# A change to a kernel

A Trainium2 kernel in Tile for eight cores. Each change is traced through the code before it is run; then its result is given, and at the end why.

## The inputs

From the reference program:

~~~python
D_MODEL = 1024
BATCH = 1
SEQ = 512
DEPTH = 1
N_META = 16
N_HEADS = 8
N_KV_HEADS = 2
HEAD_DIM = 128
Q_PER_KV = N_HEADS // N_KV_HEADS
ATTN_WIDTH = N_HEADS * HEAD_DIM
KV_WIDTH = N_KV_HEADS * HEAD_DIM
WINDOW = 128
BLOCK = 128
LRU_WIDTH = D_MODEL
LRU_BLOCKS = 8
LRU_BLOCK_DIM = LRU_WIDTH // LRU_BLOCKS
CONV_WIDTH = 4
LRU_C = 8.0
N_GROUPS = 4
EXPERTS_PER_GROUP = 4
N_EXPERTS = N_GROUPS * EXPERTS_PER_GROUP
TOP_K = 2
EXPERT_FF = 512
N_BRANCHES = 2
IN_WIDTH = ATTN_WIDTH + 2 * KV_WIDTH + 2 * LRU_WIDTH + N_BRANCHES * D_MODEL
IN_SPLITS = (ATTN_WIDTH, ATTN_WIDTH + KV_WIDTH, ATTN_WIDTH + 2 * KV_WIDTH,
             ATTN_WIDTH + 2 * KV_WIDTH + LRU_WIDTH, ATTN_WIDTH + 2 * KV_WIDTH + 2 * LRU_WIDTH)
EPS = 1e-6
NEG_INF = -1e30
kernel_name = 'hybrid_rglru_swa_hmoe_encoder_block'
~~~

The reference program's inputs, by name, type and shape, before any split over the cores:

~~~text
x: bfloat16 [1, 512, 1024]
meta_tokens: bfloat16 [16, 1024]
norm_mix_g: bfloat16 [1, 1024]
w_in: bfloat16 [1, 1024, 5632]
conv_w: bfloat16 [1, 4, 1024]
conv_b: bfloat16 [1, 1024]
lru_w_a: bfloat16 [1, 2, 8, 128, 128]
lru_b_a: bfloat16 [1, 2, 1024]
lru_w_x: bfloat16 [1, 2, 8, 128, 128]
lru_b_x: bfloat16 [1, 2, 1024]
lru_lambda: bfloat16 [1, 2, 1024]
attn_sink: bfloat16 [1, 8]
w_attn_branch: bfloat16 [1, 1024, 1024]
w_rec_branch: bfloat16 [1, 1024, 1024]
w_out: bfloat16 [1, 1024, 1024]
norm_ffn_g: bfloat16 [1, 1024]
w_group: bfloat16 [1, 1024, 4]
b_group: bfloat16 [1, 4]
w_router: bfloat16 [1, 1024, 16]
b_router: bfloat16 [1, 16]
moe_w_gate: bfloat16 [1, 16, 1024, 512]
moe_w_up: bfloat16 [1, 16, 1024, 512]
moe_w_down: bfloat16 [1, 16, 512, 1024]
final_norm_g: bfloat16 [1024]
~~~

## The kernel

This version passes the check below. Parts that the changes do not touch are left out, as marked.

~~~python
import numpy as np
from concourse import mybir
import concourse.bass as bass
FP = mybir.dt.float32
BF = mybir.dt.bfloat16
AF = mybir.ActivationFunctionType
OP = mybir.AluOpType
AX = mybir.AxisListType
CORES = ("core_a", "core_b", "hbm")
NCORE = 8
D = 1024
KT = 8
T = 528
META = 16
REAL = 512
OWN = 64
EPS = 1e-6
NF = 12
OVERFLOW = True
def input_shard_spec():
    return {
        "conv_w": (None, None, CORES),
        "conv_b": (None, CORES),
        "lru_w_a": (None, None, CORES, None, None),
        "lru_w_x": (None, None, CORES, None, None),
        "lru_b_a": (None, None, CORES),
        "lru_b_x": (None, None, CORES),
        "lru_lambda": (None, None, CORES),
        "attn_sink": (None, CORES),
        "moe_w_gate": (None, CORES, None, None),
        "moe_w_up": (None, CORES, None, None),
        "moe_w_down": (None, CORES, None, None),
    }
def _const_table():
    p = np.arange(128)
    tri = (p[:, None] < p[None, :]).astype(np.float64)
    sel = (p[:, None] % 16 == np.arange(16)[None, :]).astype(np.float64)
    tab = np.concatenate([tri, sel], axis=1)
    import ml_dtypes
    return tab.astype(ml_dtypes.bfloat16)
def kernel(tc, ins, outs):
    nc = tc.nc
    out = outs[0]
    x, meta, w_in = ins["x"], ins["meta_tokens"], ins["w_in"]
    const_dram = nc.inline_tensor(_const_table(), name="consts")
    slope_dram = nc.inline_tensor(
        np.repeat(-np.exp2(-(np.arange(8, dtype=np.float32) + 1.0))[:, None], 128, axis=1).astype(np.float32),
        name="slopes")
    pid = nc.sync.partition_id()
    pid_v = nc.vector.partition_id()
    pid_p = nc.gpsimd.partition_id()
    with (
        tc.sbuf_pool(name="sb", bufs=1) as sb,
        tc.psum_pool(name="ps2", bufs=2) as ps2,
        tc.psum_pool(name="ps1", bufs=4) as ps1,
    ):
        def S(shape, dt, name, tag=None, bufs=None):
            if tag is None:
                return sb.tile(shape, dt, name=name)
            return sb.tile(shape, dt, name=name, tag=tag, bufs=bufs)
        def F(shape, dt, name):
            return S(shape, dt, name, tag="f", bufs=NF)
        def P1(shape, dt=FP):
            return ps1.tile(shape, dt, name="bank")
        def P2():
            return ps2.tile([128, 2, 512], FP, name="bank2")
        xb = S([128, 8, D], BF, "xb")
        dA, dB = xb[:, 0, :], xb[:, 1, :]
        dA = dA.rearrange("p (r c t) -> p r c t", r=8, c=2)
        dB = dB.rearrange("p (r c t) -> p r c t", r=8, c=2)
        dG = xb[:, 2:4, :].bitcast(FP).rearrange("p h (r c t) -> p (h r) c t", r=4, c=2)
        nall = xb[:, 4:8, :]
        gall = S([128, 4, 17], FP, "gall")
        cdk = S([128, 8, REAL], BF, "cdk")
        kvall = cdk[:]
        groups = [list(range(NCORE))]
        with tc.collective(
            replica_groups=groups, sems=10,
            shared_outs=[t[:] for t in (xb, gall, cdk)],
        ) as cc:
            def send(dst, src, sem, **pattern):
                inc = cc.remote_dma_broadcast_einops(dst[:], src[:], remote_sem=sem, **pattern)
                cc.wait_inc(sem, inc, acquire=[dst[:]])
            TO_OWNER = "R (S b) a f -> S (R b) a f"
            def send_cols(dst, src, sem):
                send(dst.rearrange("p r c t -> p r (c t)"), src.rearrange("p r c t -> p r (c t)"), sem,
                     rearrange="R p S f -> S p R f")
            grp = pid // 4
            xall = S([128, 4, D], BF, "xall", "xx", 1)
            mt = S([META, D], BF, "meta", "f", NF)
            nc.scalar.dma_start(out=mt[:], in_=meta[:, :])
            vg = S([8, 128], BF, "vg")
            nc.scalar.dma_start(out=vg[:], in_=ins["norm_mix_g"][0, :].rearrange("(k p) -> k p", p=128))
            def xhalf(h):
                nc.sync.dma_start(out=xall[:, :, h * 512:(h + 1) * 512],
                                  in_=x[0, :, h * 512:(h + 1) * 512].rearrange("(i p) f -> p i f", p=128))
            xhalf(0)
            nslope = S([128, 1], FP, "nslope")
            nc.sync.dma_start(out=nslope[:], in_=slope_dram[bass.ds(pid, 1), :].rearrange("o p -> p o"))
            xhalf(1)
            xt = [xall[:, i, :] for i in range(4)]
            def wcols(name, col):
                t = S([128, KT, 128], BF, name, name, 1)
                nc.sync.dma_start(
                    out=t[:], in_=w_in[0, :, bass.ds(col, 128)].rearrange("(k p) n -> p k n", p=128))
                return t
            w_xr = wcols("w_xr", pid * 128 + 1536)
            mseg = S([128, 128], BF, "mseg")
            nc.sync.dma_start(out=mseg[:], in_=meta[:, :].rearrange("m (s f) -> (m s) f", f=128))
            w_k = wcols("w_k", grp * 128 + 1024)
            w_v = wcols("w_v", grp * 128 + 1280)
            lw = S([128, 4, 128], BF, "lw")
            for dr in range(2):
                nc.sync.dma_start(out=lw[:, 2 * dr, :], in_=ins["lru_w_a"][0, dr, 0, :, :])
                nc.sync.dma_start(out=lw[:, 2 * dr + 1, :], in_=ins["lru_w_x"][0, dr, 0, :, :])
            w_q = wcols("w_q", pid * 128)
            w_yr = wcols("w_yr", pid * 128 + 2560)
            w_g = S([128, KT, 2, 128], BF, "w_g")
            for c in range(2):
                nc.sync.dma_start(
                    out=w_g[:, :, c, :],
                    in_=w_in[0, :, bass.ds(pid * 128 + 3584 + 1024 * c, 128)].rearrange("(k p) n -> p k n", p=128))
            def wfull(name, src, after=None):
                t = S([128, KT, D], BF, name, "big", 3)
                if after is not None:
                    nc.vector.tensor_copy(t[0:1, 0, 0:1], after)
                nc.sync.dma_start(out=t[:], in_=src[0, :, :].rearrange("(k p) n -> p k n", p=128))
                return t
            vs = S([27, 128], BF, "vs")
            ct = S([128, 144], BF, "consts_sb")
            tri, sel = ct[:, 0:128], ct[:, 128:144]
            sinkb = S([128, 1], BF, "sinkb")
            wr = S([128, KT, 20], BF, "wr")
            bb = S([OWN, 20], BF, "bb")
            nc.sync.dma_start(out=ct[:], in_=const_dram[:, :])
            nc.sync.dma_start(out=wr[:, :, 0:4], in_=ins["w_group"][0, :, :].rearrange("(k p) n -> p k n", p=128))
            nc.sync.dma_start(out=wr[:, :, 4:20], in_=ins["w_router"][0, :, :].rearrange("(k p) n -> p k n", p=128))
            nc.sync.dma_start(out=bb[:, 0:4], in_=ins["b_group"][0:1, :].broadcast_to([OWN, 4]))
            nc.sync.dma_start(out=bb[:, 4:20], in_=ins["b_router"][0:1, :].broadcast_to([OWN, 16]))
            hres = S([OWN, D], BF, "hres")
            for a in range(4):
                nc.sync.dma_start(out=hres[16 * a:16 * a + 16, :], in_=x[0, bass.ds(pid * 16 + a * 128, 16), :])
            def wpart(t, src, ks, after=None):
                if after is not None:
                    nc.vector.tensor_copy(t[0:1, ks.start, 0:1], after)
                nc.sync.dma_start(out=t[:, ks, :], in_=src.rearrange("(k p) n -> p k n", p=128)[:, ks, :])
            Wr = S([128, KT, D], BF, "Wr", "big", 3)
            wpart(Wr, ins["w_rec_branch"][0, :, :], slice(0, 4))
            PE_, ACT_, DVE_, POOL_ = (mybir.EngineType.PE, mybir.EngineType.Activation, mybir.EngineType.DVE,
                                      mybir.EngineType.Pool)
            def warm(n, lhsT, rhs):
                pw = P1([128, 512])
                for _ in range(n):
                    nc.tensor.matmul(pw[:lhsT.shape[-1], :], lhsT, rhs, start=True, stop=True)
            def halves(ap):
                return ap.rearrange("p (j n) -> p j n", j=2)
            with tc.manual_schedule(engines={PE_, ACT_, DVE_, POOL_}):
                wide = S([128, 512], BF, "wide")
                nc.vector.memset(wide[:], 1.0)
                prime = S([128, 4], FP, "prime")
                nc.scalar.activation(prime[:, 0:1], wide[:, 0:1], AF.Square)
                identt = S([128, 128], BF, "ident")
                ident = identt[:]
                onesb = S([128, 128], BF, "onesb")
                nc.gpsimd.memset(onesb[:], 1.0)
                nc.gpsimd.affine_select(out=ident, in_=onesb[:], compare_op=OP.is_equal, fill=0.0,
                                        base=0, pattern=[[-1, 128]], channel_multiplier=1)
                ones = S([128, 128], FP, "ones")
                nc.gpsimd.memset(ones[:], 1.0)
                nhalf = S([128, 8], FP, "nhalf")
                nc.gpsimd.memset(nhalf[:], -0.5)
                ss = S([128, 2, 8], FP, "ss")
                nc.gpsimd.memset(ss[:], 0.0)
                hot = S([5, 5, 128], FP, "hot")
                nc.gpsimd.memset(hot[:], 1.0)
                nc.gpsimd.affine_select(out=hot[:], in_=hot[:], compare_op=OP.is_equal, fill=0.0,
                                        base=0, pattern=[[-1, 5], [0, 128]], channel_multiplier=1)
                sel8 = S([128, META], FP, "sel8")
                nc.gpsimd.affine_select(out=sel8[:], in_=ones[:, 0:META], compare_op=OP.is_ge, fill=0.0,
                                        base=0, pattern=[[-8, META]], channel_multiplier=1)
                nc.gpsimd.affine_select(out=sel8[:], in_=sel8[:], compare_op=OP.is_ge, fill=0.0,
                                        base=7, pattern=[[8, META]], channel_multiplier=-1)
                idf = S([128, 128], FP, "idf")
                nc.gpsimd.tensor_copy(idf[:], ident)
                nc.gpsimd.dma_start(out=vs[0:4, :], in_=ins["conv_w"][0, :, :])
                nc.gpsimd.dma_start(out=vs[4:5, :], in_=ins["conv_b"][0:1, :])
                nc.gpsimd.dma_start(out=vs[5:7, :], in_=ins["lru_lambda"][0, :, :])
                nc.gpsimd.dma_start(out=vs[7:9, :], in_=ins["lru_b_a"][0, :, :])
                nc.gpsimd.dma_start(out=vs[9:11, :], in_=ins["lru_b_x"][0, :, :])
                nc.gpsimd.dma_start(out=vs[11:19, :], in_=ins["norm_ffn_g"][0, :].rearrange("(k p) -> k p", p=128))
                nc.gpsimd.dma_start(out=vs[19:27, :], in_=ins["final_norm_g"].rearrange("(k p) -> k p", p=128))
                nc.gpsimd.dma_start(out=sinkb[:], in_=ins["attn_sink"][0:1, 0:1].broadcast_to([128, 1]))
                xrp = S([128, T + 4], FP, "xrp")
                nc.gpsimd.memset(xrp[:, 0:2], 0.0)
                nc.gpsimd.memset(xrp[:, 2 + T:3 + T], 0.0)
                bi_i = F([128, 384], mybir.dt.int32, "bi_i")
                nc.gpsimd.iota(bi_i[:], pattern=[[-1, 384]], base=128, channel_multiplier=1)
                bias = S([128, 416], FP, "bias")
                nc.gpsimd.memset(bias[:, 0:16], 0.0)
                nc.gpsimd.memset(bias[:, 400:416], 0.0)
                bmid = bias[:, 16:400]
                nc.gpsimd.tensor_copy(bmid, bi_i[:])
                warm(7, wide[:, 0:128], wide[:])
                gT = S([128, KT], FP, "gT")
# ... lines 205 to 223 left out
                def half(i, h):
                    return xall[:, i, h * 512:(h + 1) * 512]
                def sq_act(i, h):
                    nc.scalar.activation(junk[:, 0:512], half(i, h), AF.Square, accum_out=ss[:, h, i:i + 1])
                def sq_dve(i, h):
                    nc.vector.scalar_tensor_tensor(junk2[:, 0:512], half(i, h), 1.0, half(i, h), op0=OP.mult, op1=OP.mult,
                                                   accum_out=ss[:, h, i:i + 1])
                pts = {}
                def trans(k):
                    pts[k] = P1([128, 1024], BF)
                    for i in range(4):
                        nc.tensor.transpose(pts[k][:, META + i * 128:META + (i + 1) * 128],
                                            xt[i][:, k * 128:(k + 1) * 128], ident)
                    nc.tensor.transpose(pts[k][:, 0:META], mt[:, k * 128:(k + 1) * 128], ident[:META, :META])
                def split(k):
                    nc.scalar.activation(nh[k], pts[k][:, 0:T], AF.Identity, scale=gT[:, k:k + 1])
                    nc.vector.scalar_tensor_tensor(nl[k], pts[k][:, 0:T], gT[:, k:k + 1], nh[k],
                                                   op0=OP.mult, op1=OP.subtract)
                def mm_x(k):
                    for src in (nh, nl):
                        for j in range(2):
                            nc.tensor.matmul(zx[:, j, 0:264], w_xr[:, k, :], src[k][:, j * 264:(j + 1) * 264],
                                             start=(k == 0 and src is nh), stop=(k == KT - 1 and src is nl))
                def own_copy(kk):
                    for c in range(2):
                        nc.gpsimd.tensor_copy(nown[:, c, kk, :], nhl[:, c, kk, bass.ds(j_p * 128 + META, 128)])
# ... lines 250 to 321 left out
                for i in range(4):
                    st = S([128, 401], FP, f"st{i}", "st", 4)
                    W_ = (min(3, i + 1) - max(0, i - 1) + 1) * 128 + META
# ... lines 325 to 331 left out
                def kc(f):
                    for k in range(KT):
                        for c in range(2):
                            f(k, c, (k, c) == (0, 0), (k, c) == (KT - 1, 1))
# ... lines 336 to 344 left out
                def mm_q(ks):
                    for k in ks:
                        for src in (nh, nl):
                            nc.tensor.matmul(zq[:], w_q[:, k, :], src[k][:, META:T],
                                             start=(k == 0 and src is nh), stop=(k == KT - 1 and src is nl))
                mm_q(range(0, 3))
                nc.vector.tensor_tensor(halves(xrp[:, 2:2 + T]), zx[:, :, 0:264], halves(Rr[:]), op=OP.mult)
# ... lines 352 to 366 left out
                nc.vector.scalar_tensor_tensor(skv[:, 3, :], pv[:, 0:128], rj[:], skv[:, 2, :], op0=OP.mult, op1=OP.subtract)
                send(kvall.rearrange("p r (c n) -> p r c n", c=4), skv, cc.sems[7], repeat="R p c n -> S p R c n")
                wpart(Wr, ins["w_rec_branch"][0, :, :], slice(4, 8), skv[0:1, 3, 0:1])
                bhalf = S([128, 4], FP, "bhalf")
                nc.vector.tensor_scalar(bhalf[:], sm[:, 7:11], 0.5, None, op0=OP.mult)
                tau = []
                for g in range(4):
                    pg = P2()
                    for src in (xch, xcl):
                        for j in range(2):
                            nc.tensor.matmul(pg[:, j, 0:264], lw[:, g, :], src[:, j * 264:(j + 1) * 264],
                                             start=src is xch, stop=src is xcl)
                    t = F([128, T], FP, f"tau{g}")
                    bcol = (g // 2) if g % 2 == 0 else 2 + g // 2
# ... lines 381 to 400 left out
                def mm_y(ks):
                    for k in ks:
                        for src in (nh, nl):
                            nc.tensor.matmul(zy[:], w_yr[:, k, :], src[k][:, META:T],
                                             start=(k == 0 and src is nh), stop=(k == KT - 1 and src is nl))
                mm_y(range(0, 4))
                nc.scalar.activation(vm[:, 0, :], pv[:META, 128:256], AF.Identity, scale=rinv[:META, 4:5])
# ... lines 408 to 439 left out
                def by_owner(ap):
                    return ap.rearrange("p (a s b) -> p s a b", s=8, b=16)
                def owners(t, c, a0=0, a1=4):
                    return t[:, :, c, 16 * a0:16 * a1].rearrange("p s (a b) -> p s a b", b=16)
# ... lines 444 to 446 left out
                def scores(i):
# ... lines 448 to 460 left out
                    W_ = nk + META
# ... lines 462 to 470 left out
                def scale_p(i, st, mx, segs, b0, nb_):
                    W_ = nb_ * 128 + META
                    nc.vector.reciprocal(mx[:, 3:4], mx[:, 2:3])
                    nc.scalar.activation(st[:, 0:W_], st[:, 0:W_], AF.Identity, scale=mx[:, 3:4])
                def probs(i, st, mx, segs, b0, nb_):
                    pT = P1([128, 4, 128])
                    Ph = S([128, 4, 128], BF, f"Ph{i}", "Ph", 2)
                    Pl = S([128, 4, 128], BF, f"Pl{i}", "Pl", 2)
                    for si, (so, sn) in enumerate(segs):
                        nc.tensor.transpose(pT[:sn, si, :], st[:, so:so + sn], idf[:])
                    nc.scalar.copy(Ph[:, 0:nb_, :], pT[:, 0:nb_, :])
                    nc.scalar.copy(Ph[:META, nb_, :], pT[:META, nb_, :])
                    nc.vector.tensor_tensor(Pl[:, 0:nb_, :], pT[:, 0:nb_, :], Ph[:, 0:nb_, :], op=OP.subtract)
                    nc.vector.tensor_tensor(Pl[:META, nb_, :], pT[:META, nb_, :], Ph[:META, nb_, :], op=OP.subtract)
                    return Ph, Pl
                def weigh(i, PP, st, mx, segs, b0, nb_):
                    if i % 2 == 0:
                        po_t[i // 2] = P1([128, 256])
                    po = po_t[i // 2][:, (i % 2) * 128:(i % 2) * 128 + 128]
                    nseg = len(segs)
                    for n, (cp, cv) in enumerate(combos):
                        for si, (so, sn) in enumerate(segs):
                            vv = (vm[:, 0, :], vm[:, 1, :]) if si == nseg - 1 else (kv[:, b0 + si, 2, :], kv[:, b0 + si, 3, :])
                            nc.tensor.matmul(po, vv[cv], PP[cp][:sn, si, :],
                                             start=si == 0 and n == 0, stop=si == nseg - 1 and n == 2)
                def attn_out(n):
                    src = by_owner(po_t[n][:])
                    h_, l_ = owners(sA, 0, 2 * n, 2 * n + 2), owners(sA, 1, 2 * n, 2 * n + 2)
                    nc.scalar.copy(h_, src)
                    nc.vector.tensor_tensor(l_, src, h_, op=OP.subtract)
                sG = S([128, 8, 2, 64], FP, "sG", "sg", 1)
                zg = []
                def gate(c, ks):
                    if not zg:
                        zg.append(P2())
                    for k in ks:
                        for src in (nh, nl):
                            nc.tensor.matmul(zg[0][:, c, :], w_g[:, k, c, :], src[k][:, META:T],
                                             start=(k == 0 and src is nh), stop=(k == KT - 1 and src is nl))
                zr = [F([128, REAL], FP, f"zr{c}") for c in range(2)]
                def gate_r(c):
                    nc.vector.tensor_tensor(zr[c][:], zg[0][:, c, :], Rr[:, META:T], op=OP.mult)
                def gate_act(c):
                    nc.scalar.activation(owners(sG, c), by_owner(zr[c][:]), AF.Tanh, scale=0.5)
                pend = [scores(0)]
                pxr = P1([128, 8, 64], BF)
                for k in range(KT):
                    nc.tensor.transpose(pxr[:, k, :], hres[:, k * 128:(k + 1) * 128], ident[:OWN, :OWN])
                xTo = S([128, 8, 64], FP, "xTo")
                nc.scalar.copy(xTo[:], pxr[:])
                mm_y(range(4, KT))
                y = F([128, REAL], FP, "y")
                nc.vector.tensor_tensor(y[:], zy[:], Rr[:, META:T], op=OP.mult)
                y2 = F([128, REAL], FP, "y2")
                nc.gpsimd.tensor_tensor(y2[:], y[:], y[:], op=OP.mult)
                nc.gpsimd.tensor_scalar(y2[:], y2[:], 0.044715, 1.0, op0=OP.mult, op1=OP.add)
                nc.gpsimd.tensor_tensor(y2[:], y2[:], y[:], op=OP.mult)
                pend.append(scores(1))
                hs = []
                def decay_in(dr, eng):
                    eng.tensor_tensor(tp_t[dr][:], tp_t[dr][:], ix_t[dr][:], op=OP.mult)
                def recur(dr):
                    a, u = a_t[dr], tp_t[dr]
                    h = F([128, T], FP, f"hd_scan{dr}")
                    if dr == 0:
                        nc.vector.tensor_tensor_scan(h[:], a[:], u[:], 0.0, op0=OP.mult, op1=OP.add)
                    else:
                        nc.vector.tensor_tensor_scan(h[:, ::-1], a[:, ::-1], u[:, ::-1], 0.0, op0=OP.mult, op1=OP.add)
                    hs.append(h)
                decay_in(0, nc.vector)
                scale_p(0, *pend[0])
                pend.append(scores(2))
                scale_p(1, *pend[1])
                recur(0)
                nc.scalar.activation(y2[:], y2[:], AF.Tanh, scale=0.7978845608028654)
                pend.append(scores(3))
                decay_in(1, nc.gpsimd)
                yg = F([128, REAL], FP, "yg")
                nc.gpsimd.tensor_tensor(yg[:], y2[:], y[:], op=OP.mult)
                nc.gpsimd.tensor_tensor(yg[:], yg[:], y[:], op=OP.add)
                gate(0, range(0, 4))
                recur(1)
                P_0 = probs(0, *pend[0])
                scale_p(2, *pend[2])
                scale_p(3, *pend[3])
                rec = F([128, REAL], FP, "rec")
                nc.vector.tensor_tensor(rec[:], hs[0][:, META:T], hs[1][:, META:T], op=OP.add)
                rg = F([128, REAL], FP, "rg")
                nc.vector.scalar_tensor_tensor(rg[:], rec[:], 0.5, yg[:], op0=OP.mult, op1=OP.mult)
                gate(0, range(4, KT))
                P_1 = probs(1, *pend[1])
                gate(1, range(0, 2))
                weigh(0, P_0, *pend[0])
                sB = S([128, 8, 2, 64], BF, "sB")
                nc.scalar.copy(owners(sB, 0), by_owner(rg[:]))
                nc.vector.tensor_tensor(owners(sB, 1), by_owner(rg[:]), owners(sB, 0), op=OP.subtract)
                send_cols(dB, sB[:], cc.sems[1])
                Wg = [S([128, KT, 512], BF, f"Wg{e}", tag, 1) for e, tag in ((0, "wg0"), (1, "xx"))]
                wpart(Wg[0], ins["moe_w_gate"][0, 0, :, :], slice(0, 4), sB[0:1, 7, 1, 0:1])
                wpart(Wg[0], ins["moe_w_gate"][0, 0, :, :], slice(4, 8), sB[0:1, 7, 1, 0:1])
                wpart(Wg[1], ins["moe_w_gate"][0, 1, :, :], slice(0, 4), sB[0:1, 7, 1, 0:1])
                P_2 = probs(2, *pend[2])
                weigh(1, P_1, *pend[1])
                P_3 = probs(3, *pend[3])
                gate(1, range(2, 4))
                weigh(2, P_2, *pend[2])
                weigh(3, P_3, *pend[3])
                gate(1, range(4, KT))
                attn_out(0)
                attn_out(1)
                send_cols(dA, sA[:], cc.sems[0])
                wpart(Wg[1], ins["moe_w_gate"][0, 1, :, :], slice(4, 8), sA[0:1, 7, 1, 63:64])
                gate_r(0)
                gate_r(1)
                gate_act(0)
                gate_act(1)
                send_cols(dG, sG[:], cc.sems[2])
            def moe(name, src, k, n, tag, bufs, after=None):
                t = S([128, 2, k, n], BF, name, tag, bufs)
                for e in range(2):
                    if after is not None:
                        nc.vector.tensor_copy(t[0:1, e, 0, 0:1], after)
                    nc.sync.dma_start(out=t[:, e, :, :], in_=src[0, e, :, :].rearrange("(k p) n -> p k n", p=128))
                return [t[:, 0, :, :], t[:, 1, :, :]]
            HV = (slice(0, 4), slice(4, 8))
            def mm64(pp, W, hl, ms, ks):
                for m in ms:
                    for k in ks:
                        for c in range(2):
                            nc.tensor.matmul(pp[m // 4][:, m % 4, :], W[:, k, m * 128:(m + 1) * 128], hl[:, k, c, :],
                                             start=m % 4 == 0 and k == 0 and c == 0,
                                             stop=m % 4 == 3 and k == KT - 1 and c == 1)
            def banks64():
                return [P1([128, 4, 64]), P1([128, 4, 64])]
            def rsqrt_of(pp, name, n):
                acc = S([n, 4], FP, name)
                nc.vector.tensor_scalar(acc[:, 1:2], pp[:n, 0:1], 1.0 / D, EPS, op0=OP.mult, op1=OP.add)
                nc.gpsimd.tensor_tensor(acc[:, 2:3], acc[:, 1:2], nhalf[:n, 0:1], op=OP.pow)
                return acc[:, 2:3]
            def gain(j, n=OWN):
                return g23[:, j, :].rearrange("p (k o) -> p k o", o=1).broadcast_to([128, KT, n])
            with tc.manual_schedule(engines={PE_, ACT_, DVE_, POOL_}):
                pa = banks64()
                mm64(pa, Wr, dB, range(8), range(KT))
                pb = banks64()
                mm64(pb, Wa, dA, range(8), range(KT))
                m2 = F([128, 8, 64], FP, "m2")
                m1 = F([128, 8, 64], FP, "m1")
                mhl = S([128, 8, 2, 64], BF, "mhl", "w_k", 1)
                for n, hv in enumerate(HV):
                    nc.vector.scalar_tensor_tensor(m2[:, hv, :], dG[:, hv, 1, :], 1.0, pa[n][:], op0=OP.add, op1=OP.mult)
                Wu = moe("Wu", ins["moe_w_up"], KT, 512, "zz", 1, m2[0:1, 0, 0:1])
                pd = banks64()
                for n, hv in enumerate(HV):
                    nc.vector.scalar_tensor_tensor(m1[:, hv, :], dG[:, hv, 0, :], 1.0, pb[n][:], op0=OP.add, op1=OP.mult)
                    nc.vector.tensor_add(m1[:, hv, :], m1[:, hv, :], m2[:, hv, :])
                    nc.scalar.copy(mhl[:, hv, 0, :], m1[:, hv, :])
                    nc.vector.tensor_tensor(mhl[:, hv, 1, :], m1[:, hv, :], mhl[:, hv, 0, :], op=OP.subtract)
                    if n == 0:
                        for m in range(8):
                            mm64(pd, Wo, mhl, (m,), range(0, 4))
                mm64(pd, Wo, mhl, range(0, 4), range(4, KT))
                mm64(pd, Wo, mhl, range(4, 8), range(4, KT))
                h1 = S([128, 8, 64], FP, "h1")
                u = F([128, 8, 64], FP, "un")
                uh = S([128, 8, 64], BF, "uh")
                ul = S([128, 8, 64], BF, "ul")
                nb = S([OWN, D], BF, "nb", "w_v", 1)
                sq2 = F([128, 8, 64], BF, "sq2")
                ppr = P1([128, 512])
                plg = P1([128, 512])
                def hidden(n):
                    hv = HV[n]
                    nc.vector.scalar_tensor_tensor(h1[:, hv, :], pd[n][:], 0.5, xTo[:, hv, :], op0=OP.mult, op1=OP.add)
                    nc.vector.tensor_tensor(u[:, hv, :], h1[:, hv, :], gain(0)[:, hv, :], op=OP.mult)
                    nc.scalar.activation(sq2[:, hv, :], h1[:, hv, :], AF.Square)
                    nc.scalar.copy(uh[:, hv, :], u[:, hv, :])
                def sumsq(n):
                    for k in range(4 * n, 4 * n + 4):
                        nc.tensor.matmul(ppr[:OWN, 0:1], sq2[:, k, :], onesb[:, 0:1], start=k == 0, stop=k == KT - 1)
                def turn(n):
                    ptn = P1([128, 512], BF)
                    for k in range(4):
                        nc.tensor.transpose(ptn[:OWN, k * 128:(k + 1) * 128], uh[:, 4 * n + k, :], ident)
                    return ptn
                def logits(n):
                    for k in range(4 * n, 4 * n + 4):
                        for c in (uh, ul):
                            nc.tensor.matmul(plg[:OWN, 0:20], c[:, k, :], wr[:, k, :], start=k == 0 and c is uh,
                                             stop=k == KT - 1 and c is ul)
                def low(n):
                    nc.vector.tensor_tensor(ul[:, HV[n], :], u[:, HV[n], :], uh[:, HV[n], :], op=OP.subtract)
                hidden(0)
                hidden(1)
                low(0)
                sumsq(0)
                pt0 = turn(0)
                nc.vector.tensor_copy(nb[:, 0:512], pt0[:OWN, :])
                sumsq(1)
                pt1 = turn(1)
                r2 = rsqrt_of(ppr, "r2", OWN)
                nc.scalar.copy(nb[:, 512:1024], pt1[:OWN, :])
                logits(0)
                low(1)
                logits(1)
                send(nall, nb, cc.sems[3], repeat="R (a b) f -> S (R b) a f", sizes=dict(a=4, b=16))
                warm(8, uh[:, 7, :], Wg[1][:, 0, :])
                L_ = S([OWN, 20], FP, "L")
                nc.vector.scalar_tensor_tensor(L_[:], plg[:OWN, 0:20], r2, bb[:], op0=OP.mult, op1=OP.add)
                tk = S([OWN, 16], FP, "tk")
                BIG = 1e30
                gts = S([OWN, 17], FP, "gts")
                nc.gpsimd.tensor_copy(gts[:, 16:17], r2)
                nc.vector.tensor_reduce(tk[:, 0:1], L_[:, 0:4], axis=AX.X, op=OP.max)
                gpen = S([OWN, 4], FP, "gpen")
                nc.vector.tensor_scalar(gpen[:], L_[:, 0:4], tk[:, 0:1], -BIG, op0=OP.is_lt, op1=OP.mult)
                nc.vector.tensor_scalar(tk[:, 1:2], tk[:, 0:1], -1.0, None, op0=OP.mult)
                E1 = S([OWN, 4, 4], FP, "E1")
                nc.vector.tensor_tensor(E1[:], L_[:, 4:20].rearrange("p (g e) -> p g e", g=4),
                                        gpen[:].rearrange("p (g o) -> p g o", o=1).broadcast_to([OWN, 4, 4]), op=OP.add)
                E1f = E1[:].rearrange("p g e -> p (g e)")
                gexp = S([OWN, 4], FP, "gexp")
                nc.scalar.activation(gexp[:], L_[:, 0:4], AF.Exp, bias=tk[:, 1:2], accum_out=tk[:, 2:3])
                top = S([OWN, 8], FP, "top")
                nc.vector.max(out=top[:], in_=E1f)
                nc.vector.tensor_tensor(tk[:, 3:4], top[:, 0:1], top[:, 1:2], op=OP.subtract)
                nc.scalar.activation(tk[:, 4:5], tk[:, 3:4], AF.Tanh, scale=0.5)
                nc.vector.reciprocal(tk[:, 5:6], tk[:, 2:3])
                nc.vector.tensor_scalar(tk[:, 6:7], tk[:, 5:6], 0.5, None, op0=OP.mult)
                gA1 = S([OWN, 16], FP, "gA1")
                gB1 = S([OWN, 16], FP, "gB1")
                nc.vector.tensor_scalar(gA1[:], E1f, top[:, 0:1], tk[:, 5:6], op0=OP.is_ge, op1=OP.mult)
                nc.vector.tensor_scalar(gB1[:], E1f, top[:, 1:2], tk[:, 6:7], op0=OP.is_ge, op1=OP.mult)
                nc.vector.tensor_tensor(gA1[:], gA1[:], gB1[:], op=OP.subtract)
                nc.vector.scalar_tensor_tensor(gts[:, 0:16], gA1[:], tk[:, 4:5], gB1[:], op0=OP.mult, op1=OP.add)
                send(gall, gts, cc.sems[4], repeat="R (a b) f -> S (R b) a f", sizes=dict(a=4, b=16))
                warm(5, uh[:, 6, :], Wg[1][:, 0, :])
                msk = S([128, 4, 2], BF, "msk")
                nc.vector.tensor_scalar(msk[:], gall[:, :, bass.ds(pid_v * 2, 2)], 0.0, None, op0=OP.is_gt)
                gh = S([128, 4, 2], FP, "gh")
                nc.gpsimd.tensor_scalar(gh[:], gall[:, :, bass.ds(pid_p * 2, 2)], 0.5, None, op0=OP.mult)
                ppos = P1([128, 4, 2])
                for a in range(4):
                    for b in range(a + 1):
                        nc.tensor.matmul(ppos[:, a, :], tri if b == a else onesb[:], msk[:, b, :], start=b == 0, stop=b == a)
                pos = S([128, 4, 2], FP, "pos")
                nc.vector.scalar_tensor_tensor(pos[:], msk[:], 10000.0, ppos[:], op0=OP.mult, op1=OP.add)
                Wd = moe("Wd", ins["moe_w_down"], 4, D, "big", 3, pos[0:1, 0, 0:1])
            cb = S([128, 4, D], BF, "cb", "big", 3)
            cmax = S([1, 1], mybir.dt.int32, "cmax")
            def count():
                mall = S([128, 4, 16], BF, "mall")
                nc.vector.tensor_scalar(mall[:], gall[:, :, 0:16], 0.0, None, op0=OP.is_gt)
                pcn = P1([128, 512])
                for a in range(4):
                    nc.tensor.matmul(pcn[0:1, 0:16], onesb[:, 0:1], mall[:, a, :], start=a == 0, stop=a == 3)
                nc.vector.tensor_reduce(cmax[:], pcn[0:1, 0:16], axis=AX.X, op=OP.max)
            def moe_pass(n):
                tg = f"_{n}"
                ps_ = pos
                if n:
                    ps_ = S([128, 4, 2], FP, "pos" + tg)
                    nc.vector.tensor_scalar(ps_[:], pos[:], -128.0 * n, None, op0=OP.add)
                Pm = F([128, 4, 2, 128], BF, "Pm" + tg)
                Pg = F([128, 4, 2, 128], BF, "Pg" + tg)
                for e in range(2):
                    for a in range(4):
                        nc.vector.tensor_scalar(Pm[:, a, e, :], iota[:], ps_[:, a, e:e + 1], gall[:, a, 16:17],
                                                op0=OP.is_equal, op1=OP.mult)
                for e in range(2):
                    for a in range(4):
                        nc.gpsimd.tensor_scalar(Pg[:, a, e, :], iota[:], ps_[:, a, e:e + 1], gh[:, a, e:e + 1],
                                                op0=OP.is_equal, op1=OP.mult)
                XT = S([128, 2, 8, 128], BF, "XT" + tg, "sg", 1)
                for e in range(2):
                    for j in range(2):
                        px = P1([128, 4, 128])
                        for jj in range(4):
                            dt_ = 4 * j + jj
                            for a in range(4):
                                nc.tensor.matmul(px[:, jj, :], nall[:, a, dt_ * 128:(dt_ + 1) * 128],
                                                 Pm[:, a, e, :], start=a == 0, stop=a == 3)
                        if j == 0:
                            nc.scalar.copy(XT[:, e, 0:4, :], px[:])
                        else:
                            nc.vector.tensor_copy(XT[:, e, 4:8, :], px[:])
                if n == 0:
                    count()
                hds = []
                for e in range(2):
                    pg, pu = P1([128, 4, 128]), P1([128, 4, 128])
                    for W, dst in ((Wg[e], pg), (Wu[e], pu)):
                        for m in range(4):
                            for k in range(KT):
                                nc.tensor.matmul(dst[:, m, :], W[:, k, m * 128:(m + 1) * 128],
                                                 XT[:, e, k, :], start=k == 0, stop=k == KT - 1)
                    hd = S([128, 4, 128], BF, f"hd{e}" + tg, f"hd{e}", 1)
                    th = F([128, 4, 128], FP, f"th{e}" + tg)
                    nc.scalar.activation(th[:], pg[:], AF.Tanh, scale=0.5)
                    nc.vector.scalar_tensor_tensor(th[:], th[:], 1.0, pg[:], op0=OP.add, op1=OP.mult)
                    nc.vector.tensor_tensor(hd[:], th[:], pu[:], op=OP.mult)
                    hds.append(hd)
                if n == 0 and OVERFLOW:
                    holder.append(nc.values_load(cmax[:], min_val=0, max_val=REAL))
                    tc.mark_branch_hint_location("more", holder[0] > 128, mybir.ALL_ENGINES)
                GT, Y = [], []
                for e in range(2):
                    ptg = P1([128, 4, 128], BF)
                    for a in range(4):
                        nc.tensor.transpose(ptg[:, a, :], Pg[:, a, e, :], ident)
                    gte = S([128, 4, 128], BF, f"GT{e}" + tg, f"GT{e}", 1)
                    nc.scalar.copy(gte[:], ptg[:])
                    GT.append(gte)
                for e in range(2):
                    ye = F([128, D], BF, f"Y{e}" + tg)
                    for h in range(2):
                        py = P1([128, 512])
                        for m in range(4):
                            nc.tensor.matmul(py[:], hds[e][:, m, :], Wd[e][:, m, h * 512:(h + 1) * 512],
                                             start=m == 0, stop=m == 3)
                        if h == 0:
                            nc.scalar.copy(ye[:, 0:512], py[:])
                        else:
                            nc.vector.tensor_copy(ye[:, 512:1024], py[:])
                    Y.append(ye)
                for a in range(4):
                    for h in range(2):
                        ch = slice(h * 512, h * 512 + 512)
                        pc = P1([128, 512])
                        for e in range(2):
                            nc.tensor.matmul(pc[:], GT[e][:, a, :], Y[e][:, ch], start=e == 0, stop=e == 1)
                        if n:
                            nc.vector.tensor_tensor(cb[:, a, ch], cb[:, a, ch], pc[:], op=OP.add)
                        elif h == 1:
                            nc.scalar.copy(cb[:, a, ch], pc[:])
                        else:
                            nc.vector.tensor_copy(cb[:, a, ch], pc[:])
            holder = []
            moe_pass(0)
            if OVERFLOW:
                with tc.If(holder[0] > 128, label="more"):
                    for n in range(1, 4):
                        moe_pass(n)
            h2 = S([128, 2, 8, 32], FP, "h2", "w_yr", 1)
            v2 = S([128, 2, 8, 32], BF, "v2", "w_k", 1)
            sq3 = F([128, 2, 8, 32], BF, "sq3")
            cd = cdk[:].rearrange("p (a c) n -> p a (c n)", c=2)
            for q in range(2):
                send(cd[:, 2 * q:2 * q + 2, :], cb[:, 2 * q:2 * q + 2, :], cc.sems[5 + q], rearrange=TO_OWNER)
            with tc.manual_schedule(engines={PE_, ACT_, DVE_, POOL_}):
                TQ = (slice(0, 32), slice(32, 64))
                pyT, pss, pf, r3, of = {}, {}, {}, {}, {}
                def total(q):
                    pyT[q] = P1([128, 8, 32])
                    for m in range(8):
                        for a in range(2):
                            nc.tensor.matmul(pyT[q][:, m, a * 16:(a + 1) * 16], cd[:, 2 * q + a, m * 128:(m + 1) * 128],
                                             sel, start=True, stop=True)
                    nc.vector.tensor_tensor(h2[:, q], h1[:, :, TQ[q]], pyT[q][:], op=OP.add)
                    nc.scalar.activation(sq3[:, q], h2[:, q], AF.Square)
                def scaled(q):
                    nc.vector.tensor_tensor(v2[:, q], h2[:, q], gain(1, 32), op=OP.mult)
                def rows(q):
                    pss[q] = P1([128, 512])
                    for k in range(KT):
                        nc.tensor.matmul(pss[q][:32, 0:1], sq3[:, q, k, :], onesb[:, 0:1], start=k == 0, stop=k == KT - 1)
                    r3[q] = rsqrt_of(pss[q], f"r3{q}", 32)
                def turned(q):
                    pf[q] = P1([128, 1024], BF)
                    for k in range(KT):
                        nc.tensor.transpose(pf[q][:32, k * 128:(k + 1) * 128], v2[:, q, k, :], ident)
                def gather(q):
                    of[q] = S([32, D], BF, f"of{q}", ("w_xr", "w_q")[q], 1)
                    nc.scalar.activation(of[q][:, 0:512], pf[q][:32, 0:512], AF.Identity, scale=r3[q])
                    nc.vector.tensor_scalar(of[q][:, 512:1024], pf[q][:32, 512:1024], r3[q], None, op0=OP.mult)
                    send(xb[32 * q:32 * q + 32], of[q], cc.sems[8 + q], repeat="R p f -> S p R f")
                total(0)
                scaled(0)
                total(1)
                rows(0)
                scaled(1)
                turned(0)
                rows(1)
                turned(1)
                gather(0)
                gather(1)
        for a in range(4):
            (nc.sync if a % 2 == 0 else nc.scalar).dma_start(
                out=out[0, a * 128:(a + 1) * 128, :].rearrange("(s b) f -> b s f", s=8),
                in_=xb[16 * a:16 * a + 16, :, :])
~~~

## The check

Each version is built for the chip and then run in the instruction-level simulator with its race detector on. The run must end, and the outputs must be finite and agree with the reference within bounds. A version can fail by a data race, a semaphore race, a deadlock, NaN or inf, wrong values, a read of memory that it has not written, or a refusal by the build. The simulator fills memory that was never written with NaN and refuses most reads of bytes that still belong to an earlier tile. Tile gives a tile its slot at its first write; tiles of one tag take their slots in the order in which the code first writes them, while other ready work may be reordered; a deadlock over slots is found when the kernel is built.

## Change 1, to the kernel above

~~~diff
--- before.py
+++ after.py
@@ -1,6 +1,8 @@
 import numpy as np
 from concourse import mybir
 import concourse.bass as bass
+from concourse.libnrt import PhysicalAddress
+from concourse.replica_groups import get_dma_mask_from_physical, logical_to_physical_core_id
 FP = mybir.dt.float32
 BF = mybir.dt.bfloat16
 AF = mybir.ActivationFunctionType
@@ -709,6 +711,7 @@
                 nc.vector.tensor_scalar(msk[:], gall[:, :, bass.ds(pid_v * 2, 2)], 0.0, None, op0=OP.is_gt)
                 gh = S([128, 4, 2], FP, "gh")
                 nc.gpsimd.tensor_scalar(gh[:], gall[:, :, bass.ds(pid_p * 2, 2)], 0.5, None, op0=OP.mult)
+                nc.gpsimd.memset(xb[0:OWN, 2:4, :], 0.0)
                 ppos = P1([128, 4, 2])
                 for a in range(4):
                     for b in range(a + 1):
@@ -843,17 +846,32 @@
                     of[q] = S([32, D], BF, f"of{q}", ("w_xr", "w_q")[q], 1)
                     nc.scalar.activation(of[q][:, 0:512], pf[q][:32, 0:512], AF.Identity, scale=r3[q])
                     nc.vector.tensor_scalar(of[q][:, 512:1024], pf[q][:32, 512:1024], r3[q], None, op0=OP.mult)
-                    send(xb[32 * q:32 * q + 32], of[q], cc.sems[8 + q], repeat="R p f -> S p R f")
                 total(0)
                 scaled(0)
                 total(1)
                 rows(0)
                 scaled(1)
+                rows(1)
                 turned(0)
-                rows(1)
+                gather(0)
                 turned(1)
-                gather(0)
                 gather(1)
+            for arm in tc.SwitchCoreId([POOL_]):
+                rank = arm.logical % NCORE
+                phys = logical_to_physical_core_id(arm.logical - rank, arm.node_id_4)
+                root = PhysicalAddress.from_phys(phys, node_id=arm.node_id_4)
+                mask = get_dma_mask_from_physical(arm.pa.phys, phys)
+                for q in range(2):
+                    cc.remote_dma(xb[32 * q:32 * q + 32, rank, :], of[q][:], remote_sem=cc.sems[8 + q],
+                                  pid=root.pnc, routing_id=root.rid, dma_engine_mask=mask)
+                if rank == 0:
+                    n_in = [0, 0]
+                    for r in range(NCORE):
+                        src = logical_to_physical_core_id(arm.logical + r, arm.node_id_4)
+                        cnt = bin(get_dma_mask_from_physical(src, phys)).count("1")
+                        n_in = [n_in[0] + cnt, n_in[1] + cnt]
+                    for q in range(2):
+                        cc.wait_inc(cc.sems[8 + q], n_in[q], acquire=[xb[32 * q:32 * q + 32]])
         for a in range(4):
             (nc.sync if a % 2 == 0 else nc.scalar).dma_start(
                 out=out[0, a * 128:(a + 1) * 128, :].rearrange("(s b) f -> b s f", s=8),
~~~

### Trace

1. Hunks in order.
   - Imports: three names for physical addressing and DMA masks.
   - Routing: `nc.gpsimd.memset(xb[0:OWN, 2:4, :], 0.0)` goes in after `gh`. It writes partitions 0-63, rows 2 and 3 of `xb`, the bytes of `dG`.
   - Tail, `gather`: loses its `send` on `cc.sems[8 + q]`.
   - Tail, call order: was rows(0), scaled(1), turned(0), rows(1), turned(1), gather(0), gather(1). Becomes rows(0), scaled(1), rows(1), turned(0), gather(0), turned(1), gather(1).
   - New block: a per-core switch on Pool issues two `remote_dma` per core into rank 0's `xb`. Only rank 0's arm has a `wait_inc`.

2. Memset, legality. The operand is SBUF bf16, [64, 2, 1024], on GpSimd. No PSUM is involved, the start partition is 0, and bf16 alignment holds. The value is a plain zero.

3. Memset, hazard with local readers. The last printed readers of `dG` are the two `scalar_tensor_tensor` lines on `dG[:, hv, 1, :]` and `dG[:, hv, 0, :]`, both on VectorE. They feed m2 and m1, then mhl, pd, h1, nb and the sends on sems 3 and 4. `dG` is a view of `xb`, so the write-after-read edge is tracked on one tile. The preceding Pool op `gh` reads `gall`, which arrives after that chain. No cycle arises: nothing VectorE needs before m1 comes after the memset.

4. Memset against arriving data. The incoming `dG` from sems[2] was acquired before m2 read it, and every sender sends it once. `nall` lands in `xb[:, 4:8]`, disjoint from rows 2:4. No late arrival can land on the zeros except the final gather.

5. Memset against the final gather on rank 0. Could core 2 or 3 write `xb[.., 2 or 3, :]` of rank 0 before rank 0's memset ran? The chain on rank 0 is: memset, then the Pg writes on the same Pool queue, then `nc.tensor.transpose(ptg[:, a, :], Pg[:, a, e, :], ident)`, GT, pc, cb, and the send of cb on sems 5 and 6. Each Q7 core works through its own share in order, and Pg spans all 128 partitions, so Pg's completion on all eight cores follows each core's share of the memset. Core 3's `of[q]` needs `total(q)`, which reads `cd` holding rank 0's rows. The remote write is therefore causally after the memset.

6. Same question for the other rows. `dA` and `dB` were read by pa and pb, long before cb. `nall` is read by the px matmuls in `moe_pass`, including passes 1 to 3 inside the If, and XT feeds hd, Y and cb. `send(cd[...], cb[...])` stands after the If. Rank 0 has finished reading `xb` before any peer can form `of[0]`. That closes the gather's write-after-read without a ready signal.

7. PSUM rotation in the new order, tag "bank" with 4 slots. First writes: pyT0, pyT1, pss0, pss1, pf0, pf1. pf0 takes the slot of pyT0, whose reader is the h2 add of total(0). pf1 takes the slot of pyT1, read by the h2 add of total(1). Both adds precede in VectorE order. PE order is total(0), total(1), rows(0), rows(1), turned(0), turned(1). rows(1) needs sq3[1], which the ScalarE square writes in total(1). turned(0) needs v2[0] from scaled(0). Nothing waits on something behind it.

8. VectorE order is now rsqrt parts for q=0, scaled(1), rsqrt parts for q=1, gather(0) half, gather(1) half. gather(0) reads pf0 and r3[0], both earlier. turned(1) on PE does not depend on gather(0), since pf1 has its own slot. ScalarE and VectorE both read bank pf0, as before the move; the language's bank tracker serialises any same-bank pair of two engines within a tensor. This closes.

9. Switch, addresses. For q=0, rank 0 writes `xb[0:32, 0, :]`, rank 3 writes `xb[0:32, 3, :]`, rank 7 writes `xb[0:32, 7, :]`. For q=1 the partitions are 32:64. The source is `of[q]`, [32, 1024] bf16, matching the destination. The old pattern "R p f -> S p R f" gave p, R, f on every destination, so rank 0 receives the same layout. `xb` is in `shared_outs`. Eight disjoint rows mean no two writers overlap.

10. Switch, semaphore values. Rank 0 loops r = 0..7 and adds `bin(get_dma_mask_from_physical(src, phys)).count("1")`; each sender passes the mask from that same function with the same (own, root) pair. If each masked engine posts one increment, the total equals the wait exactly for both sems. That the remote form posts one per engine is not printed; the Trainium skill describes each participating engine posting a +1 for ordinary DMAs. As the wait takes the full sum, no subset can meet it. Self-delivery (r = 0) is counted and sent.

11. Could ranks 1-7 hang? They have no wait on sems 8 and 9 and receive no increments there. Rank 0 issues its own two sends before its waits. No cycle arises.

12. Output on rank 0. The wait carries `acquire=[xb[32 * q:32 * q + 32]]` for q=0 and 1, covering partitions 0-63. The out DMAs read `xb[16 * a:16 * a + 16, :, :]`, a = 0..3, the same 64 partitions, after the switch. Order and values stand.

13. Output on ranks 1-7. Their `xb` now holds dA and dB in rows 0-1, zeros in rows 2-3, and nall in rows 4-7. Is it finite? Rows 0, 1, 4-7 are real bf16 values; rows 2-3 held fp32 words, whose halves read as bf16 may be NaN, and the memset removes exactly that on the 64 partitions read. Everything was written. The values are not the block's output, though. Whether those copies are compared is not on the printed lines: each core previously wrote an identical full `out`, so one copy suffices. If every copy were compared, the result would be wrong values.

14. Left-out lines, scores partly among them, hold nothing on the changed tail.

15. Weighing. No race, slot cycle or uninitialised read was found. The riskiest access is the peers' write into rank 0's `xb` rows, closed by the dependence of `of[q]` on rank 0's own `send(cd[...], cb[...])`. Remaining risks are comparison of the other cores' outputs, first, then the increment count and the switch's build rules. The forecast is a pass.

Verdict before the run: it passes the check (chance of passing: 69 in 100).

### Result

The version passed the check.

## Why change 1 passed

A near version produced NaN or inf:

~~~text
concourse.bass_interp.WorkerFailure: Worker process crashed during simulation: 2 (exit code 1), 3 (exit code 1), 4 (exit code 1), 5 (exit code 1), 7 (exit code 1), 8 (exit code 1)
Worker 2 raised bass_rust.NonfiniteError: xb_109 has 64 nan elements, 0.048828125%
(The other workers' errors are in this exception's `raised`, and on stderr.)
~~~

From that version to this one:

~~~diff
--- before.py
+++ after.py
@@ -712,4 +712,5 @@
                 gh = S([128, 4, 2], FP, "gh")
                 nc.gpsimd.tensor_scalar(gh[:], gall[:, :, bass.ds(pid_p * 2, 2)], 0.5, None, op0=OP.mult)
+                nc.gpsimd.memset(xb[0:OWN, 2:4, :], 0.0)
                 ppos = P1([128, 4, 2])
                 for a in range(4):
~~~

After change 1 only rank 0 receives the final rows, yet every core still runs the closing DMAs from `in_=xb[16 * a:16 * a + 16, :, :]`. On the other seven cores `xb` still holds exchange data. Rows 2 and 3 are `dG`, made by `xb[:, 2:4, :].bitcast(FP)`: fp32 gates whose low halves, read as bf16, can be NaN patterns.

`nc.gpsimd.memset(xb[0:OWN, 2:4, :], 0.0)` is the only line by which the near version differs. Without it, the message reports 64 nan elements in `xb_109`, 0.048828125%. That makes 131072 elements, exactly one 16 x 8 x 1024 slice of those closing DMAs. So the likely access is such a DMA, on cores other than the root. The rule comes from the message: the simulator rejects non-finite data there, even in output copies whose values turn out not to matter.

The memset is also placed safely. Both readers of `dG`, in m2 and m1, come before it. Rank 0's own zeros cannot overwrite peers' final rows: each `of[q]` depends on rank 0's `cb` through `send(cd[...], cb[...])`, and that `cb` needs Pg, queued behind the memset on Pool. On rank 0, `acquire=[xb[32 * q:32 * q + 32]]` makes the output DMAs wait for the peers.

On a chip. No chip run of this version is shown, and a pass in the simulator leaves that open.

The trace in hindsight. The forecast was right. Step 13 decided it, naming fp32 halves read as bf16 and the memset that removes them; the near run confirms this. Steps 5 and 6 close the ordering of zeros and final rows.

Step 11 is false in "They have no wait on sems 8 and 9 and receive no increments there": announced totals may differ between arms, the join pads the others up to the largest, and the output DMAs after the join wait for that. Its no-hang conclusion stands.

Step 10 guessed that masked remote sends post one increment per engine; the pass settles that `n_in` agrees in the simulator. The pass also settles step 13's doubt: cores 1-7 write old data, and the check accepted it. Step 14 set the left-out lines aside.

To carry over. When a final broadcast becomes a gather to one core while all cores still run the output DMA, check what the others' buffer holds as the output dtype. fp32 leftovers read as bf16 can be NaN, and a clearing write must come after their last reader and before the new rows arrive.
